# Splitting the first row's output store into three column pieces in a hand-synchronised softmax-minus-one-hot kernel

A Trainium2 kernel in Tile, reviewed for correctness before it was run.

## The reference

~~~python
import numpy as np
def setup_inputs():
    batch, seq_len, vocab = 8, 1024, 8192
    logits = np.random.randn(batch, seq_len, vocab).astype(np.float32)
    labels = np.random.randint(0, vocab, (batch, seq_len)).astype(np.int32)
    return {
        "logits": logits,
        "labels": labels,
    }
def reference(logits: np.ndarray, labels: np.ndarray) -> np.ndarray:
    logits_max = np.max(logits, axis=-1, keepdims=True)
    exp_logits = np.exp(logits - logits_max)
    softmax = exp_logits / np.sum(exp_logits, axis=-1, keepdims=True)
    batch, seq_len, vocab = logits.shape
    one_hot = np.zeros_like(logits)
    batch_idx = np.arange(batch)[:, None]
    seq_idx = np.arange(seq_len)[None, :]
    one_hot[batch_idx, seq_idx, labels] = 1.0
    return (softmax - one_hot).astype(np.float32)
import numpy as _np_drawn
_drawn = setup_inputs
def setup_inputs():
    _np_drawn.random.seed(115843249)
    return _drawn()
~~~

## The kernel before

This version passed the check below.

~~~python
from contextlib import ExitStack
import concourse.bass as bass
import concourse.tile as tile
from concourse import mybir
from concourse._compat import with_exitstack
P = 128
G = 2
SLOTS = 3
LOADS = "r" * 32
LAST = 4
@with_exitstack
def kernel_body(
    ctx: ExitStack,
    tc: tile.TileContext,
    logits: bass.AP,
    labels: bass.AP,
    out: bass.AP,
):
    nc = tc.nc
    fp32 = mybir.dt.float32
    i32 = mybir.dt.int32
    i16 = mybir.dt.int16
    Act = mybir.ActivationFunctionType
    Alu = mybir.AluOpType
    x_nv = logits.flatten_outer_dims()
    o_nv = out.flatten_outer_dims()
    N, V = x_nv.shape
    T = N // P
    B = T // G
    lab_bp = labels.rearrange("a b -> (a b)").rearrange("(b q) -> b q", q=G * P)
    x_b = x_nv.rearrange("(b p j) v -> b p j v", p=P, j=G)
    o_b = o_nv.rearrange("(b p j) v -> b p j v", p=P, j=G)
    const = ctx.enter_context(tc.tile_pool(name="const", bufs=1))
    psum = ctx.enter_context(tc.tile_pool(name="psum", bufs=1, space=bass.MemoryType.PSUM))
    X = const.tile([P, SLOTS, G, V], fp32)
    lab_raw = const.tile([B, G * P], labels.dtype)
    lab_f = const.tile([B, G, P], fp32)
    ident = const.tile([B, B], fp32)
    lab = const.tile([P, G, B], fp32)
    m, s, r = (const.tile([P, T], fp32, name=n) for n in ("m", "s", "r"))
    iota = psum.tile([P, V], i16)
    lab_ps = iota[:].bitcast(fp32)[:, :T].rearrange("p (j b) -> p j b", j=G)
    with tc.tile_critical():
        sem = tc.alloc_semaphore
        got = [[sem(f"got{i}{q}") for q in range(2)] for i in range(SLOTS)]
        put = [[sem(f"put{i}{q}") for q in range(2)] for i in range(SLOTS)]
        lab_got, dve, act, pe, pool = (sem(n) for n in ("lab_got", "dve", "act", "pe", "pool"))
        count = {}
        def run(engine, waits, counter, method, **operands):
            waits = list(dict.fromkeys(waits))
            for w in waits[:-1]:
                engine.wait_ge(*w)
            instruction = getattr(engine, method)(**operands)
            for w in waits[-1:]:
                instruction._wait_ge(*w)
            step = 16 if method == "dma_start" else 1
            instruction.then_inc(counter, step)
            count[counter.name] = count.get(counter.name, 0) + step
            return counter, count[counter.name]
        w_raw = run(nc.scalar, [], lab_got, "dma_start", out=lab_raw[:], in_=lab_bp)
        w = run(nc.gpsimd, [], pool, "memset", ap=ident[:], constant=0.0)
        w_ident = run(
            nc.gpsimd, [w], pool, "affine_select",
            out=ident[:], in_=ident[:], compare_op=Alu.not_equal, fill=1.0,
            base=0, pattern=[[-1, B]], channel_multiplier=1,
        )
        made = X[:, SLOTS - 1, G - 1, :].bitcast(i16)[:, :V]
        w_made = run(
            nc.gpsimd, [], pool, "iota", out=made, pattern=[[1, V]], base=0, channel_multiplier=0
        )
        step = mybir.dt.size(labels.dtype) // 4
        lab32 = lab_raw[:].bitcast(i32).rearrange("b (p j s) -> b j p s", j=G, s=step)
        w_lab = run(nc.vector, [w_raw], dve, "tensor_copy", out=lab_f[:], in_=lab32[:, :, :, 0])
        for j in range(G):
            w = run(
                nc.tensor, [w_ident, w_lab], pe, "transpose",
                out=lab_ps[:, j, :], in_=lab_f[:, j, :], identity=ident[:],
            )
        w_turned = run(nc.vector, [w], dve, "tensor_copy", out=lab[:], in_=lab_ps)
        w_iota = run(
            nc.vector, [w_turned, w_made], dve, "tensor_scalar",
            out=iota[:].bitcast(i32), in0=made.bitcast(i32), scalar1=0, scalar2=None, op0=Alu.bitwise_or,
        )
        every, rows = slice(0, P), slice(0, G)
        one = [slice(j, j + 1) for j in range(G)]
        halves = [slice(i, P, 2) for i in range(2)]
        PIECES = {
            "r": [(every, js) for js in one],
            "s": [(ps, js) for js in one for ps in halves],
            "t": [(ps, one[0]) for ps in halves] + [(every, js) for js in one[1:]],
            "w": [(every, rows)],
        }
        def meets(a, b):
            sets = [[set(range(*d.indices(n))) for d, n in zip(p, (P, G))] for p in (a, b)]
            return all(x & y for x, y in zip(*sets))
        loaded, stored, finished = {}, {}, []
        last_made = [((every, slice(G - 1, G)), w_iota)]
        def load(b):
            loaded[b] = []
            before = stored.get(b - SLOTS, last_made if b == SLOTS - 1 else [])
            for piece in PIECES[LOADS[b]]:
                ps, js = piece
                free = [w for other, w in before if meets(piece, other)]
                queue = nc.scalar if ps == halves[1] else nc.sync
                w = run(
                    queue, free, got[b % SLOTS][js.start], "dma_start",
                    out=X[ps, b % SLOTS, js, :], in_=x_b[b, ps, js, :],
                )
                loaded[b].append((piece, w))
        def store(t, done, c=slice(0, V)):
            b, j = divmod(t, G)
            piece = (every, one[j])
            w = run(
                nc.scalar, [done], put[b % SLOTS][j], "dma_start",
                out=o_b[b, :, j, c], in_=X[:, b % SLOTS, j, c],
            )
            stored.setdefault(b, []).append((piece, w))
        def row(t):
            return X[:, t // G % SLOTS, t % G, :]
        def row_max(t):
            b, j = divmod(t, G)
            arrived = {w[0].name: w for piece, w in loaded[b] if meets(piece, (every, one[j]))}
            return run(
                nc.vector, arrived.values(), dve, "tensor_reduce",
                out=m[:, t : t + 1], in_=row(t), axis=mybir.AxisListType.X, op=Alu.max, negate=True,
            )
        for b in range(SLOTS):
            load(b)
        w_max = row_max(0)
        for t in range(T):
            x = row(t)
            label = lab[:, t % G, t // G : t // G + 1]
            w = run(
                nc.scalar, [w_max], act, "activation",
                out=x, in_=x, func=Act.Exp, bias=m[:, t : t + 1], scale=1.0, accum_out=s[:, t : t + 1],
            )
            w_sum = run(nc.vector, [w], dve, "reciprocal", out=r[:, t : t + 1], in_=s[:, t : t + 1])
            if t + 1 < T:
                if (t + 1) % G == 0 and (t + 1) // G >= SLOTS:
                    load((t + 1) // G)
                w_max = row_max(t + 1)
            if t > 0:
                store(t - 1, finished[t - 1])
            n = 1 if t + 1 < T else LAST
            cols = [slice(i * V // n, (i + 1) * V // n) for i in range(n)]
            scaled = [
                run(
                    nc.scalar, [w_sum], act, "activation",
                    out=x[:, c], in_=x[:, c], func=Act.Copy, bias=0.0, scale=r[:, t : t + 1],
                )
                for c in cols
            ]
            done = [
                run(
                    nc.vector, [w], dve, "scalar_tensor_tensor",
                    out=x[:, c], in0=iota[:, c], scalar=label, in1=x[:, c],
                    op0=Alu.is_equal, op1=Alu.subtract, reverse1=True,
                )
                for c, w in zip(cols, scaled)
            ]
            finished.append(done[-1])
        half = V // 2
        store(T - 1, done[LAST // 2 - 1], slice(0, half))
        store(T - 1, done[LAST - 1], slice(half, V))
        for b in range(B - SLOTS, B):
            last = {w[0].name: w for _, w in stored[b]}
            for w in last.values():
                nc.scalar.wait_ge(*w)
_INS = ['logits', 'labels']
_OUTS = [((8, 1024, 8192), 'float32')]
def kernel(**inputs):
    import numpy as _np
    import concourse.bacc as _bacc
    import concourse.tile as _tile
    from concourse import mybir as _mybir
    from concourse.bass_utils import run_bass_kernel_spmd as _run
    nc = _bacc.Bacc("TRN2", target_bir_lowering=False, num_devices=1)
    arrays, args = {}, []
    for name in _INS:
        a = _np.ascontiguousarray(inputs[name])
        if a.dtype.kind in "iu":
            a = a.astype(_np.int64)
        arrays[f"in_{name}_dram"] = a
        args.append(nc.dram_tensor(f"in_{name}_dram", a.shape, _mybir.dt.from_np(a.dtype), kind="ExternalInput").ap())
    for i, (shape, dtype) in enumerate(_OUTS):
        dt = _mybir.dt.from_np(_np.dtype(dtype))
        args.append(nc.dram_tensor(f"out_{i}_dram", shape, dt, kind="ExternalOutput").ap())
    with _tile.TileContext(nc) as tc:
        kernel_body(tc, *args)
    r = _run(nc, [arrays], core_ids=[0])
    got = tuple(r.results[0][f"out_{i}_dram"] for i in range(len(_OUTS)))
    return got[0]
~~~

## The change

The kernel streams rows of logits through three SBUF slots, computes softmax minus the one-hot label in place, and stores each finished row from the scalar queue. The change divides the store of row tile 0 into three column ranges of 512, 1536 and 6144 through the new `FIRST` list, so that output traffic begins with a small transfer. All other rows but the last keep one full-width store, and the existing bookkeeping in `stored` and `count` carries the extra completions.

~~~diff
--- before.py
+++ after.py
@@ -7,8 +7,9 @@
 G = 2
 SLOTS = 3
 LOADS = "r" * 32
 LAST = 4
+FIRST = [slice(0, 512), slice(512, 2048), slice(2048, 8192)]
 @with_exitstack
 def kernel_body(
     ctx: ExitStack,
     tc: tile.TileContext,
@@ -139,9 +140,10 @@
                 if (t + 1) % G == 0 and (t + 1) // G >= SLOTS:
                     load((t + 1) // G)
                 w_max = row_max(t + 1)
             if t > 0:
-                store(t - 1, finished[t - 1])
+                for c in FIRST if t == 1 else [slice(0, V)]:
+                    store(t - 1, finished[t - 1], c)
             n = 1 if t + 1 < T else LAST
             cols = [slice(i * V // n, (i + 1) * V // n) for i in range(n)]
             scaled = [
                 run(
~~~

## The check

The check is the build for the chip, then a run in the instruction-level simulator with its race detector on. The run must end, and the outputs must be finite and agree with the reference within bounds. The ways it can end:

A. it passes
B. a data race: two accesses to the same memory (SBUF, PSUM or DRAM) that nothing orders, a PSUM bank conflict among them
C. a semaphore race: a wait that different increments can meet, or an increment or clear that is not ordered with a wait and can change what the wait sees
D. deadlock or hang: instructions wait on each other for ever, whether the build finds the cycle, the simulator stops, or the run times out
E. NaN or inf turns up in an output or on the way
F. wrong values: finite, but they differ from the reference by more than the check allows
G. a read of memory that was never written or still holds another tile's data, or an access out of bounds
H. the build refuses the kernel: no space, an operand or instruction that the hardware rules do not allow, or a check of the builder such as low-precision accumulation
I. the chip stops the program with an error

## The review, before the run

**Geometry.** N = 8192, so T = 64 and B = 32. `FIRST` covers 0..512, 512..2048 and 2048..8192, which is exactly V with no gap or overlap. `for c in FIRST if t == 1 else [slice(0, V)]` parses as a conditional iterable. At t = 1 it stores t - 1 = 0, and `finished[0]` exists by then. `store` already took a column slice for the last row, so its access patterns are of a known kind. Safe.

**Data read by the stores.** All three DMAs wait on `finished[0]`, the DVE count after `scalar_tensor_tensor` has written the whole row (n = 1 for t = 0). Nothing writes that row again before load(3). Safe.

**Slot reuse.** Row 0 sits in X[:, 0, 0, :], which load(3) overwrites. `stored[0]` now holds three entries for `(every, one[0])`: (put00, 16), (put00, 32) and (put00, 48). All three meet the piece being loaded, so the load ends up waiting for 48, which is the sum of all three increments. The bytes are protected and no data race follows.

**Later counts on put00.** The store for b = 3 makes 64, and load(6) waits for 64. `run` keeps running totals, so the shift by 32 is carried everywhere. The b = 3 store depends on its load, which waited for 48, so no later increment can stand in for an earlier one. Every target is reachable, and no deadlock appears.

**Intermediate waits.** This is the place of least trust. `load` builds `free = [w for other, w in before if meets(piece, other)]` without reducing it to one wait per semaphore. `run` only drops identical pairs with `dict.fromkeys`, and the three values differ.

The sync engine therefore executes `wait_ge(put00, 16)`, then `wait_ge(put00, 32)`, and the DMA itself carries 48. The three stores each add 16 to put00. They are issued back to back from `nc.scalar`, and all three wait on the same DVE value. No store waits for another to complete.

The Trainium skill's page on DMA says completion is not FIFO per issuing engine, and that DMAs in flight together on one semaphore can fill each other's counts. So the wait for 16 can be met by the 512-column store, by either other store, or by a mixture of partial completions. The wait for 32 can be met by any two. Only 48 has a single meaning.

The sync queue probably reaches the wait early. After load(2), its next instruction is load(3)'s first wait, so it can be parked on 16 while all three stores are in flight. A race detector that requires each wait to have a determined set of increments has reason to refuse this. The later wait for 48 makes the numbers right but does not make the earlier waits unambiguous.

**Comparison with the passing version.** There, the last row also put two DMAs on one `put` semaphore. The only reader was the tail, `last = {w[0].name: w for _, w in stored[b]}`, which keeps just the final total. `row_max` reduces its arrivals the same way. `load` never had to, because every store it waited on was a single DMA. The split breaks that assumption in the one place without the reduction.

**What could save it.** The detector may treat same-queue stores as completing in order, since all three leave from `nc.scalar` with 128 partitions. In that case 16 and 32 would be determined.

**Other items.** PSUM use, the iota and label setup, the Exp with `accum_out`, the reciprocal and the dtypes are untouched. Each DRAM byte of row tile 0 is written once. `c` in the comprehensions has its own scope. The added waits are standalone except the last, so no instruction carries more than one. Numerics are unchanged.

Chances: A 25%, B 3%, C 67%, D 2%, E 0.5%, F 0.5%, G 0.5%, H 1%, I 0.5%.

Forecast: C.

## The result

The version failed with a semaphore race.

~~~text
SemaphoreRace: SP (I-127) waits for semaphore $106 put00 >= 16, which can be met by Activation (I-101) (incremented it to 16) and also by Activation (I-103) (incremented it to 48): on hardware the wait may pass after either.
~~~

## The repair

A later version passed the same check. Against the failing version:

~~~diff
--- before.py
+++ after.py
@@ -101,7 +101,7 @@
             before = stored.get(b - SLOTS, last_made if b == SLOTS - 1 else [])
             for piece in PIECES[LOADS[b]]:
                 ps, js = piece
-                free = [w for other, w in before if meets(piece, other)]
+                free = list({w[0].name: w for other, w in before if meets(piece, other)}.values())
                 queue = nc.scalar if ps == halves[1] else nc.sync
                 w = run(
                     queue, free, got[b % SLOTS][js.start], "dma_start",
~~~

## Why

**The fault.** Two pieces of code combine. The change makes row tile 0 leave in three DMAs: `for c in FIRST if t == 1 else [slice(0, V)]:` calls `store(t - 1, finished[t - 1], c)` three times. Each call increments `put[0][0]`, named put00, by 16 and appends one entry to `stored[0]`, so the recorded targets are 16, 32 and 48.

The other piece is in `load`, which the change does not touch: `free = [w for other, w in before if meets(piece, other)]`. At t = 5 the code calls load(3), which reuses slot 0 and takes `before` from `stored[0]`. For the piece of row j = 0 all three entries meet it. In `run`, `dict.fromkeys` drops only identical pairs, so all three waits survive. SP gets standalone waits for 16 and 32, and the load DMA carries the wait for 48.

**The arithmetic of the message.** The three stores are issued one after another from `nc.scalar`. All wait on the same DVE value, and none waits for another. With steps of 16 and the two values in the message, put00 goes 0, 16, 32, 48 in the simulated run.

"Activation (I-101) (incremented it to 16)" is therefore the first store, and "Activation (I-103) (incremented it to 48)" is the third. Before load(3) finishes, only these stores increment put00. The only place that asks for put00 >= 16 is load(3)'s first wait, so that wait is SP's I-127.

No store waits for another, and, as the message puts it, the 16 that was recorded for the first can also be met by the third. The wait does not name one event. A wait for 48 does, because it needs all three increments.

**The repair.** The only changed line is `free = list({w[0].name: w for other, w in before if meets(piece, other)}.values())`. The dict keeps one wait per semaphore, and a later entry replaces an earlier one. `store` appends in the order of the running total, so the survivor is the largest target: 48 for put00 in load(3). The waits on put00 for 16 and 32 are no longer issued.

Nothing is weakened, since reaching 48 implies having passed 16 and 32. The load into row 0 of slot 0 still starts only after all three stores have completed. Where only one entry exists, as for `last_made` or the later one-DMA stores, the list is unchanged. The repair takes out the ambiguous waits themselves and hides no hazard, because the wait that protected the bytes was there before and remains.

**Lines with no part in it.** The repair keeps the contents of `FIRST`, the `store` function and the three-way split as they were, so this split passes once `load` waits on put00 for the total alone. The tail already reduced its waits with `last = {w[0].name: w for _, w in stored[b]}`, so the last row's two stores on one semaphore left no partial wait in the version before the change, which passed.

**Not settled.** The tool names only the wait for 16. Whether it would also have objected to the wait for 32 is not shown, though the same reasoning applies. Whether three separate semaphores would have passed is not run. Nothing shown tells whether the split makes the kernel faster.

## On a chip

In this kernel the fault would probably do no harm on a chip: the load that overwrites the row also waits for put00 >= 48, which needs all three stores, so passing 16 or 32 early releases nothing. This rests on the code, together with the Trainium skill's page on DMA, which says that DMAs in flight on one semaphore can fill each other's counts. By the same page, a kernel that acted on the 16 alone could overwrite data still being read.

## The review in hindsight

The review was right in both letter and cause. The deciding step was following the three entries out of `stored` into the unchanged `load` and seeing that "`run` only drops identical pairs with `dict.fromkeys`, and the three values differ." From there it concluded "Only 48 has a single meaning", which matches the tool's report on put00 >= 16.

The comparison with `row_max` and the tail, which both reduce to one wait per semaphore, pointed to the missing reduction that the repair later added.

Its one reservation was that the detector "may treat same-queue stores as completing in order". The result closes that: the detector counted the first and third stores, both from Activation, as able to meet the wait. The remark that SP "probably reaches the wait early" was not needed, since nothing in the code orders the completions among themselves or ahead of SP's wait.

## What to carry to other kernels

When one DMA is split into several on the same semaphore, find every reader of that semaphore and check that it waits for no partial total of the split, and that no later increment on the semaphore can stand in for one of the pieces. DMAs in flight together have no fixed completion order, even from one issuing engine, so a partial total does not identify which of them has finished. Here a later wait for the full count protected the data, but the race detector still rejected the earlier partial wait; check whether a helper that gathers waits reduces them to the largest target per semaphore.
